# A change to a kernel

A Trainium2 kernel in Tile. Each change is traced through the code before it is run; then its result is given, and at the end why.

## The inputs

From the reference program:

~~~python
D_MODEL = 1024
BATCH = 1
SEQ = 512
DEPTH = 1
D_CONV = D_MODEL
CONV_WIDTH = 3
MLA_HEADS = 8
QK_NOPE = 128
QK_ROPE = 64
V_HEAD = 128
Q_LORA = 256
KV_LORA = 128
ROPE_THETA = 10000.0
Q_BLOCK = 128
MEM_LEN = 256
MEM_HEADS = 4
MEM_HEAD_DIM = D_MODEL // MEM_HEADS
N_EXPERTS = 16
EXPERT_FF = 1024
CAPACITY_FACTOR = 2
EPS = 1e-6
IN_COLS = 3 * D_CONV + Q_LORA + KV_LORA + QK_ROPE + 2 * D_MODEL
kernel_name = "hybrid_conv_mla_ec_moe_encoder"
_drawn_inputs = setup_inputs
def setup_inputs(seed: int = 0) -> dict:
    key = jax.random.key(seed)
    ks = jax.random.split(key, 32)
    def w(k, shape, fan_in):
        return jax.random.normal(k, shape, jnp.float32) * fan_in ** -0.5
    def g(k, shape):
        return 1.0 + 0.02 * jax.random.normal(k, shape, jnp.float32)
    def bias(k, shape):
        return 0.02 * jax.random.normal(k, shape, jnp.float32)
    L = DEPTH
    return {
        "x": jax.random.normal(ks[0], (BATCH, SEQ, D_MODEL), jnp.float32),
        "mem": jax.random.normal(ks[1], (BATCH, MEM_LEN, D_MODEL), jnp.float32),
        "norm_mix_g": g(ks[2], (L, D_MODEL)),
        "w_in": w(ks[3], (L, D_MODEL, IN_COLS), D_MODEL),
        "conv_w": w(ks[4], (L, CONV_WIDTH, D_CONV), CONV_WIDTH),
        "conv_b": bias(ks[5], (L, D_CONV)),
        "w_conv_out": w(ks[6], (L, D_CONV, D_MODEL), D_CONV),
        "q_norm_g": g(ks[7], (L, Q_LORA)),
        "w_uq": w(ks[8], (L, Q_LORA, MLA_HEADS * (QK_NOPE + QK_ROPE)), Q_LORA),
        "kv_norm_g": g(ks[9], (L, KV_LORA)),
        "w_ukv": w(ks[10], (L, KV_LORA, MLA_HEADS * (QK_NOPE + V_HEAD)), KV_LORA),
        "w_mla_out": w(ks[11], (L, MLA_HEADS * V_HEAD, D_MODEL), MLA_HEADS * V_HEAD),
        "b_gate": bias(ks[12], (L, 2 * D_MODEL)),
        "w_mix_out": w(ks[13], (L, D_MODEL, D_MODEL), D_MODEL),
        "norm_mem_g": g(ks[14], (L, D_MODEL)),
        "norm_memkv_g": g(ks[15], (L, D_MODEL)),
        "w_mem_q": w(ks[16], (L, D_MODEL, MEM_HEADS * MEM_HEAD_DIM), D_MODEL),
        "w_mem_kv": w(ks[17], (L, D_MODEL, 2 * MEM_HEADS * MEM_HEAD_DIM), D_MODEL),
        "w_mem_out": w(ks[18], (L, MEM_HEADS * MEM_HEAD_DIM, D_MODEL), MEM_HEADS * MEM_HEAD_DIM),
        "norm_moe_g": g(ks[19], (L, D_MODEL)),
        "w_router": w(ks[20], (L, D_MODEL, N_EXPERTS), D_MODEL),
        "w_exp_gate": w(ks[21], (L, N_EXPERTS, D_MODEL, EXPERT_FF), D_MODEL),
        "w_exp_up": w(ks[22], (L, N_EXPERTS, D_MODEL, EXPERT_FF), D_MODEL),
        "w_exp_down": w(ks[23], (L, N_EXPERTS, EXPERT_FF, D_MODEL), EXPERT_FF),
        "norm_final_g": g(ks[24], (D_MODEL,)),
    }
def setup_inputs(seed=0):
    import zlib
    import numpy as np
    out = dict(_drawn_inputs(seed))
    spreads = {}
    factors = {'conv_b': 4.179,
     'q_norm_g': 8.0,
     'kv_norm_g': 8.0,
     'b_gate': 8.0,
     'norm_mem_g': 8.0,
     'norm_memkv_g': 8.0,
     'norm_moe_g': 4.159,
     'norm_final_g': 2.852}
    for name, (base, spread) in spreads.items():
        noise = np.random.default_rng([zlib.crc32(name.encode()), seed]).standard_normal(out[name].shape)
        drawn = base * np.exp(spread * noise) if base else spread * noise
        out[name] = __import__('jax').numpy.asarray(drawn.astype(out[name].dtype))
    for name, factor in factors.items():
        out[name] = (out[name] * factor).astype(out[name].dtype)
    return out
~~~

## The kernel

This version passes the check below. Parts that the changes do not touch are left out, as marked.

~~~python
import numpy as np
from collections import deque
from contextlib import ExitStack
from itertools import chain
import concourse.bass as bass
import concourse.tile as tile
from concourse import mybir
from concourse._compat import with_exitstack
FT = mybir.dt.float32
FR = mybir.dt.float32r
AF = mybir.ActivationFunctionType
OP = mybir.AluOpType
AX = mybir.AxisListType
T, D = 512, 1024
KT = 8
NT = 4
H, DN, DR, DV = 8, 128, 64, 128
QL, KL = 256, 128
M, MH = 256, 4
E, F, C = 16, 1024, 64
EPS = 1e-6
SLOT = 2048
NSLOT = 22
SPLIT_AHEAD = 2
MEM_RESERVE, RES_MM, RES_X = 30, 30, 3
WARM = 15
S_GMIX, S_CW, S_CB, S_QG, S_KVG, S_BG = 0, 8, 32, 40, 42, 43
S_GMEM, S_GMKV, S_GMOE, S_WR, S_ID, S_IOTA = 59, 67, 75, 83, 83 + KT * E, 83 + KT * E + 128
S_N = S_IOTA + C
ENTRIES = ([("cq", 0), ("cq", 1), ("ckv", 0), ("kr", 0)]
# ... lines 31 to 40 left out
ENTRY_INDEX = {e: i for i, e in enumerate(ENTRIES)}
NCHUNK = (len(ENTRIES) + 1) // 2
PAIR_CHUNKS = 24
NXCHUNK = E // 2 * PAIR_CHUNKS
@with_exitstack
def layer_kernel(ctx: ExitStack, tc: tile.TileContext, x, mem, small, rope, dense, experts, gfin, out):
    nc = tc.nc
    V, A, PE = nc.vector, nc.scalar, nc.tensor
    cst = ctx.enter_context(tc.tile_pool(name="cst", bufs=1))
    scrp = ctx.enter_context(tc.tile_pool(name="scr", bufs=8))
    minip = ctx.enter_context(tc.tile_pool(name="mini", bufs=3))
    slotp = ctx.enter_context(tc.tile_pool(name="slots", bufs=1))
    psp = ctx.enter_context(tc.tile_pool(name="ps", bufs=1, space=bass.MemoryType.PSUM))
    ctx.enter_context(tc.manual_schedule())
    uid = [0]
    def nm(s):
        uid[0] += 1
        return f"{s}_{uid[0]}"
    free_slots, free_banks = deque(range(NSLOT)), deque(range(8))
    class Slot:
        def __init__(self, dt, name):
            assert free_slots, f"no slot for {name}"
            self.i = free_slots.popleft()
            self.t = slotp.tile([128, SLOT], dt, name=nm(name), tag=f"slot{self.i}")
        def v(self, pat, **kw):
            return self.t.rearrange("p (" + pat + ") -> p " + pat, **kw)
        def free(self):
            free_slots.append(self.i)
    class Bank:
        def __init__(self, name="bank"):
            assert free_banks, "no bank"
            self.i = free_banks.popleft()
            self.t = psp.tile([128, 512], FT, name=nm(name), tag=f"bank{self.i}")
        def free(self):
            free_banks.append(self.i)
    def scr(dt=FT, name="scr"):
        return scrp.tile([128, 512], dt, name=nm(name), tag="scr")
    def mini(dt, name):
        return minip.tile([128, 1024], dt, name=nm(name), tag="mini")
    def cs(shape, dt=FT, name="c"):
        return cst.tile(shape, dt, name=nm(name))
    def f32(ap):
        return ap.bitcast(FT)
    def split(src, hi, lo):
        A.copy(hi, src)
        V.tensor_tensor(lo, src, f32(hi), op=OP.subtract)
    def split_scaled(src, by, hi, lo):
        A.activation(hi, src, AF.Copy, scale=by)
        V.scalar_tensor_tensor(lo, src, by, f32(hi), op0=OP.mult, op1=OP.subtract)
    raw, ent = {}, {}
    st = {"chunk": 0, "split": 0, "xchunk": 0}
    xraw = deque()
    def load_dense(upto):
        while st["chunk"] < min(upto, NCHUNK):
            s = Slot(FT, "raw")
            nc.sync.dma_start(s.t, dense[st["chunk"]])
            raw[st["chunk"]] = s
            st["chunk"] += 1
    def prep(upto, ahead=2, pieces=1):
        upto = min(upto, len(ENTRIES))
        load_dense((upto + 1) // 2 + ahead)
        while st["split"] < upto:
# ... lines 103 to 112 left out
            if i % 2 == 1 or i == len(ENTRIES) - 1:
                raw.pop(i // 2).free()
    def load_experts(reserve):
        while st["xchunk"] < NXCHUNK and len(free_slots) > reserve:
            s = Slot(FT, "xw")
            i = st["xchunk"]
            if i < NXCHUNK - 2:
                nc.sync.dma_start(s.t, experts[i])
            elif i == NXCHUNK - 1:
                for c in range(0, SLOT, 1024):
                    for j, t in ((i - 1, xraw[-1]), (i, s)):
                        nc.sync.dma_start(t.t[:, c:c + 1024], experts[j][:, c:c + 1024])
            xraw.append(s)
            st["xchunk"] += 1
    class Entry:
        def __init__(self, name, i, ahead=SPLIT_AHEAD):
            self.i = ENTRY_INDEX[(name, i)]
            prep(self.i + 1 + ahead)
            self.s = ent.pop(self.i)
            v = self.s.v("s c", s=2)
            self.hi, self.lo = v[:, 0], v[:, 1]
        def free(self):
            self.s.free()
    class Mac:
        def __init__(self, o, n):
            self.o, self.n, self.k = o, n, 0
        def one(self, lhsT, rhs):
            PE.matmul(self.o, lhsT, rhs, start=self.k == 0, stop=self.k == self.n - 1)
            self.k += 1
        def three(self, l, r):
            self.one(l[0], r[0])
            self.one(l[0], r[1])
            self.one(l[1], r[0])
    class Proj:
        def __init__(self, name, i, act, n=512):
            self.e, self.act, self.n = Entry(name, i), act, n
            self.b = Bank(name)
            self.m = Mac(self.b.t[:, 0:n], 3 * KT)
        def run(self, k0, k1):
            for k in range(k0, k1):
                w = slice(k * 128, k * 128 + 128)
                self.m.three((self.e.hi[:, w], self.e.lo[:, w]), self.act[k])
            if k1 == KT:
                self.e.free()
            return self.b
    def proj(name, i, act, n=512):
        return Proj(name, i, act, n).run(0, KT)
    def tiny(n=1, name="tiny"):
        return cst.tile([128, n], FT, name=nm(name), tag=f"tiny{n}", bufs=8)
    def col(o):
        return sm[:, o:o + 1]
# ... lines 164 to 171 left out
    ident = sm[:, S_ID:S_ID + 128]
# ... lines 173 to 180 left out
    def load_table(func):
        A.activation(table, eps, func)
    load_table(AF.Sqrt)
    one = cs([128, 1], name="one")
    V.memset(one, 1.0)
    ones = one.to_broadcast([128, 128])
    def keep_warm(b, n):
        for _ in range(n):
            PE.matmul(b.t, ones, one.to_broadcast([128, 512]), start=True, stop=True)
    pads = []
    for i in range(2):
# ... lines 192 to 194 left out
        pads.append(p)
    def rstd_parts(ss, width, n=1):
        m, r, t = tiny(n), tiny(n), tiny(n)
        A.activation(r, ss, AF.Sqrt, bias=eps, scale=1.0 / width)
        V.tensor_scalar(m, ss, 1.0 / width, EPS, op0=OP.mult, op1=OP.add)
        V.reciprocal(r, r)
        if n == 1:
            V.tensor_scalar(t, m, r, r, op0=OP.mult, op1=OP.mult)
        else:
            V.tensor_tensor(t, m, r, op=OP.mult)
            V.tensor_tensor(t, t, r, op=OP.mult)
        V.tensor_scalar(t, t, -0.5, 1.5, op0=OP.mult, op1=OP.add)
        return r, t
    def rstd(ss, width, n=1, out=None):
        r, t = rstd_parts(ss, width, n)
        out = tiny(n) if out is None else out
        V.tensor_tensor(out, r, t, op=OP.mult)
        return out
    def sq_act(src, acc):
        A.activation(scr(name="junk"), src, AF.Square, accum_out=acc)
    def sq_dve(src, acc):
        V.scalar_tensor_tensor(scr(name="junk"), src, 1.0, src, op0=OP.mult, op1=OP.mult, accum_out=acc)
    def evac_scaled(b, n, gj, hi, lo):
        A.activation(hi, b.t[:, :n], AF.Identity, scale=gj)
        V.scalar_tensor_tensor(lo, b.t[:, :n], gj, f32(hi), op0=OP.mult, op1=OP.subtract)
        b.free()
    def transpose_scaled(rows, g, dst):
        for j in range(KT):
            b = Bank("tr")
            for a, r in enumerate(rows):
                PE.transpose(b.t[:, a * 128:(a + 1) * 128], r[:, j * 128:(j + 1) * 128], ident)
            evac_scaled(b, len(rows) * 128, col(g + j), *dst[j])
            yield j
    def act_slots(n, name):
        ss = [Slot(FR, name) for _ in range(n // 2)]
        vs = [s.v("k s t", k=2, s=2) for s in ss]
        return ss, [(vs[k // 2][:, k % 2, 0], vs[k // 2][:, k % 2, 1]) for k in range(n)]
# ... lines 232 to 236 left out
        sa = tiny()
# ... lines 238 to 245 left out
        V.tensor_scalar(ht[a], xt[a], r, t, op0=OP.mult, op1=OP.mult)
# ... lines 247 to 265 left out
    def square(b):
        q = scr(name="sq")
        A.activation(q, b.t, AF.Square)
        return q
# ... lines 270 to 286 left out
    def latent_sums():
        b1, b2 = Bank("ssq"), Bank("sskv")
        PE.matmul(b1.t, ones, q0, start=True, stop=False)
        PE.matmul(b1.t, ones, q1, start=False, stop=True)
        PE.matmul(b2.t, ones, q2, start=True, stop=True)
        return b1, b2
# ... lines 293 to 299 left out
        V.tensor_tensor(t, m, r, op=OP.mult)
        V.tensor_tensor(t, t, r, op=OP.mult)
        yield
        V.tensor_scalar(t, t, -0.5, 1.5, op0=OP.mult, op1=OP.add)
        V.tensor_tensor(r, r, t, op=OP.mult)
# ... lines 305 to 342 left out
        A.activation(g, b.t, AF.Sigmoid, bias=col(S_BG + i))
        b.free()
        b = proj("co", i, yT)
        V.tensor_tensor(mc[i], b.t, g, op=OP.mult)
# ... lines 347 to 355 left out
        A.activation(gm[i], b.t, AF.Sigmoid, bias=col(S_BG + KT + i))
# ... lines 357 to 364 left out
    def evac_late(f, b, *args):
        def g():
            f(b.t, *args)
            b.free()
        late.append(g)
    def flush():
        for g in late:
            g()
        late.clear()
# ... lines 374 to 389 left out
    scale = float((DN + DR) ** -0.5)
    def head_k(h):
        s = Slot(FR, "qk")
        w = s.v("q s t", q=2, s=2)
        heads[h] = (s, (w[:, 0, 0], w[:, 0, 1]), (w[:, 1, 0], w[:, 1, 1]))
        b = Bank("kn")
        c = slice(h * 128, h * 128 + 128)
        Mac(b.t, 3).three((e_uk.hi[:, c], e_uk.lo[:, c]), ckvT)
        evac_late(split, b, *heads[h][2])
        if h == H - 1:
            e_uk.free()
    def uq_mac(e, o, part):
        m = Mac(o, 6)
        for k in range(2):
            c = slice(part * 256 + k * 128, part * 256 + k * 128 + 128)
            m.three((e.hi[:, c], e.lo[:, c]), cqT[k])
    def head_q(h):
        e = uq[h // 2]
        b = Bank("qn")
        uq_mac(e, b.t, h % 2)
        evac_late(split_scaled, b, scale, *heads[h][1])
        if h % 2 == 1:
            uq.pop(h // 2).free()
    def pair_rope(hp):
# ... lines 414 to 416 left out
        yield
        sw, r = scr(name="sw"), scr(name="rot")
        for o in range(0, 128, 64):
            A.copy(sw[o:o + 32], b.t[o + 32:o + 64])
            A.copy(sw[o + 32:o + 64], b.t[o:o + 32])
            if o == 0:
                yield
        V.tensor_tensor(r, b.t, cosT, op=OP.mult)
        b.free()
        yield
        V.tensor_tensor(sw, sw, sinT, op=OP.mult)
        V.tensor_tensor(r, r, sw, op=OP.add)
        yield
        w = mini(FR, "qr")
        qrope[2 * hp], qrope[2 * hp + 1] = w[:, 0:512], w[:, 512:1024]
        for q in range(2):
            o = qrope[2 * hp + q]
            i, j = slice(q * 64, q * 64 + 64), slice(64 - q * 64, 128 - q * 64)
            split_scaled(r[i], scale, o[i], o[j])
    o_s, oT = [], {}
    S, ST, P, PT = {}, {}, {}, {}
    def scores(u):
        h, qt = divmod(u, NT)
        b = S[u] = Bank("sc")
        m = Mac(b.t, 5)
        qs = slice(qt * 128, qt * 128 + 128)
        q, k = heads[h][1], heads[h][2]
        m.three((q[0][:, qs], q[1][:, qs]), k)
        rr = slice((h % 2) * 64, (h % 2) * 64 + 64)
        m.one(qrope[h][:, qs], krT[0])
        m.one(qrope[h][rr, qs], krT[1][rr])
        if qt == NT - 1:
            heads[h][0].free()
    def smax(u):
        s4 = ST[u] = tiny(4)
        V.tensor_reduce(s4[:, 0:1], S[u].t, axis=AX.X, op=OP.max, negate=True)
    def sexp(u):
        s4, b = ST[u], S.pop(u)
        P[u] = scr(name="p")
        A.activation(P[u], b.t, AF.Exp, bias=s4[:, 0:1], accum_out=s4[:, 1:2])
        b.free()
    def srecip(u):
        V.reciprocal(ST[u][:, 2:3], ST[u][:, 1:2])
    def snorm(u):
        A.activation(P[u], P[u], AF.Copy, scale=ST.pop(u)[:, 2:3])
    TB = {}
    def ptrans(u):
        p = P.pop(u)
        b = TB[u] = Bank("pt")
        for kt in range(NT):
            PE.transpose(b.t[:, kt * 128:(kt + 1) * 128], p[:, kt * 128:(kt + 1) * 128], ident)
    def pevac(u, part):
        half, i = divmod(u, 2)
        if part == 0 and i == 0:
            s = Slot(FR, "pt")
            PT[half] = (s, s.v("s k q", s=2, k=NT))
        src = TB[u].t.rearrange("p (k q) -> p k q", k=NT)
        hi, lo = (PT[half][1][:, x, :, i * 128:(i + 1) * 128] for x in range(2))
        if part == 0:
            A.copy(hi, src)
        else:
            V.tensor_tensor(lo, src, f32(hi), op=OP.subtract)
            TB.pop(u).free()
    def pv(half):
        h, hf = divmod(half, 2)
        if hf == 0 and h % 2 == 0:
            s = Slot(FR, "o")
            o_s.append(s)
            w = s.v("k s t", k=2, s=2)
            for k in range(2):
                oT[h + k] = (w[:, k, 0], w[:, k, 1])
        s, w = PT.pop(half)
        b = Bank("pv")
        m = Mac(b.t[:, 0:256], 3 * NT)
        c = slice(h % 4 * DV, h % 4 * DV + DV)
        for kt in range(NT):
            m.three((vv[h // 4][kt][0][:, c], vv[h // 4][kt][1][:, c]), (w[:, 0, kt], w[:, 1, kt]))
        s.free()
        if h % 4 == 3 and hf == 1:
            for s in v_s[h // 4]:
                s.free()
        qs = slice(hf * 256, hf * 256 + 256)
        hi, lo = oT[h]
        evac_late(lambda t: split(t[:, 0:256], hi[:, qs], lo[:, qs]), b)
# ... lines 501 to 515 left out
    NU = H * NT
# ... lines 517 to 519 left out
    for u in range(NU + 5):
        h, qt = divmod(u, NT)
        if ok(u - 1):
            smax(u - 1)
# ... lines 524 to 528 left out
        flush()
        if rg is not None:
            if next(rg, 0) == 0:
                rg = None
        if ok(u):
            if qt == 1 and h % 2 == 0 and h + 2 < H:
                uq[h // 2 + 1] = Entry("uq", h // 2 + 1, ahead=0)
            if h == H - 1 and qt < 2:
                prep(ENTRY_INDEX["mo", qt] + 1, ahead=1)
        if ok(u - 1):
# ... lines 539 to 543 left out
        if ok(u - 3):
            ptrans(u - 3)
        if ok(u) and h + 1 < H:
            if qt == 0:
                head_k(h + 1)
            if qt == 1:
                head_q(h + 1)
            if qt == 2 and h % 2 == 0 and h + 2 < H:
                rg = pair_rope(h // 2 + 1)
                next(rg)
# ... lines 554 to 563 left out
        if u == NU + 3:
            mo[1].run(3, 6)
        if u >= 6 and u % 2 == 0:
            pv((u - 6) // 2)
    flush()
    mo[0].run(6, 7)
    mo[1].run(6, 7)
    for s in [lat, lat2]:
        s.free()
    load_table(AF.Sqrt)
    xs = [Slot(FT, "x") for _ in range(2)]
    xt = [xs[a // 2].v("a d", a=2)[:, a % 2] for a in range(NT)]
    for a in range(NT):
        nc.sync.dma_start(xt[a], xv[:, a])
    mx_s, mxT = [], []
    for i in range(KT):
        if i % 2 == 0:
            s = Slot(FR, "mx")
            mx_s.append(s)
            w = s.v("k s t", k=2, s=2)
# ... lines 584 to 588 left out
        elif i < 3:
            b = mo[i].run(7, 8)
        else:
            b = proj("mo", i, oT)
        t0, t1 = scr(), scr()
        V.tensor_tensor(t0, b.t, gm[i], op=OP.mult)
        b.free()
        V.tensor_tensor(t1, t0, mc[i], op=OP.add)
        split(t1, *mxT[i])
        if i == 3:
# ... lines 599 to 602 left out
    for s in o_s:
        s.free()
    me_s = Slot(FT, "mem")
    me = me_s.v("a d", a=2)
    nc.sync.dma_start(me, mem.rearrange("(a p) d -> p a d", p=128))
    for a in range(2):
        q, sa = tiny(2), tiny()
        for n in range(2):
            sq_act(me[:, a, n * 512:(n + 1) * 512], q[:, n:n + 1])
        V.tensor_tensor(sa, q[:, 0:1], q[:, 1:2], op=OP.add)
        V.tensor_scalar(me[:, a], me[:, a], rstd(sa, D), None, op0=OP.mult)
    mT_s = [Slot(FR, "mT") for _ in range(2)]
    mTv = [s.v("k s t", k=4, s=2) for s in mT_s]
    mT = [(mTv[k // 4][:, k % 4, 0], mTv[k // 4][:, k % 4, 1]) for k in range(KT)]
    class Rows:
        def __init__(self, name, n, src, nt):
            self.name, self.n, self.src = name, n, src
            self.banks = [Bank(name) for _ in range(nt)]
            self.macs = [Mac(b.t, 3 * KT) for b in self.banks]
            self.e = {}
        def entry(self, kp):
            self.e[kp] = Entry(self.name, self.n * 4 + kp)
        def part(self, kp, rows):
            e = self.e[kp]
            for kk in range(2):
                c = slice(kk * 512, kk * 512 + 512)
                hi, lo = self.src[kp * 2 + kk]
                for a in rows:
                    ts = slice(a * 128, a * 128 + 128)
                    self.macs[a].three((hi[:, ts], lo[:, ts]), (e.hi[:, c], e.lo[:, c]))
        def step(self, kp):
            self.entry(kp)
            self.part(kp, range(len(self.banks)))
            self.e.pop(kp).free()
        def done(self, f):
            for a, b in enumerate(self.banks):
                f(a, b)
                b.free()
    ss1 = cs([128, NT, 2], name="ss1")
    def add_x(n):
        def f(a, b):
            c = slice(n * 512, n * 512 + 512)
            V.tensor_tensor(xt[a][:, c], b.t, xt[a][:, c], op=OP.add)
            sq_act(xt[a][:, c], ss1[:, a, n:n + 1])
        return f
    r_ = Rows("mix", 0, mxT, NT)
    for kp in range(4):
        r_.step(kp)
    r_.done(add_x(0))
    for _ in transpose_scaled([me[:, 0], me[:, 1]], S_GMKV, mT):
        pass
    me_s.free()
    r_ = Rows("mix", 1, mxT, NT)
    for kp in range(4):
        r_.step(kp)
    prep(ENTRY_INDEX["mk", 3], ahead=2)
    r_.done(add_x(1))
    for s in mx_s:
        s.free()
    hs = [Slot(FT, "hs") for _ in range(2)]
    ht = [hs[a // 2].v("a d", a=2)[:, a % 2] for a in range(NT)]
    hm_s, hmT = act_slots(KT, "hm")
    mk_s = [Slot(FR, "mk") for _ in range(2)]
    mkv = [s.v("k s t", k=4, s=2) for s in mk_s]
    mk = [(mkv[i // 4][:, i % 4, 0], mkv[i // 4][:, i % 4, 1]) for i in range(KT)]
    def mem_key(i):
        b = proj("mk", i, mT, n=M)
        split(b.t[:, 0:M], *mk[i])
        b.free()
    mem_key(0)
    sa = tiny(NT)
    V.tensor_tensor(sa, ss1[:, :, 0], ss1[:, :, 1], op=OP.add)
    r1 = rstd(sa, D, NT)
    for a in range(NT):
        if a % 2:
            A.activation(ht[a], xt[a], AF.Identity, scale=r1[:, a:a + 1])
        else:
            V.tensor_scalar(ht[a], xt[a], r1[:, a:a + 1], None, op0=OP.mult)
    load_table(AF.Exp)
    tr = transpose_scaled(ht, S_GMEM, hmT)
    for i in range(1, KT):
        mem_key(i)
        if i >= 3:
            next(tr)
    mv_s = [Slot(FR, "mv") for _ in range(2)]
    mvv = [s.v("s c", s=2) for s in mv_s]
    for n in range(2):
        r_ = Rows("mv", n, mT, 2)
        c = slice(n * 512, n * 512 + 512)
        for kp in range(4):
            r_.step(kp)
            if n == 0:
                next(tr, None)
# ... lines 696 to 703 left out
    MS, MST, MP, MPT = {}, {}, {}, {}
    def mem_q(i):
        h, c = divmod(i, 2)
        if c == 0:
            s = Slot(FR, "mq")
            w = s.v("k s t", k=2, s=2)
            mq[h] = (s, [(w[:, k, 0], w[:, k, 1]) for k in range(2)])
        b = proj("mq", i, hmT)
        split(b.t, *mq[h][1][c])
        b.free()
    def mem_scores(u):
        h, qp = divmod(u, 2)
        b = MS[u] = Bank("ms")
        for q in range(2):
            m = Mac(b.t[:, q * M:(q + 1) * M], 6)
            qs = slice(qp * 256 + q * 128, qp * 256 + q * 128 + 128)
            for k in range(2):
                hi, lo = mq[h][1][k]
                m.three((hi[:, qs], lo[:, qs]), mk[h * 2 + k])
        if qp == 1:
            mq.pop(h)[0].free()
    def mem_softmax(u):
        b = MS.pop(u)
        s8 = tiny(8).rearrange("p (s q) -> p s q", q=2)
        V.tensor_reduce(s8[:, 0], b.t.rearrange("p (q k) -> p q k", q=2), axis=AX.X, op=OP.max)
        V.tensor_scalar(s8[:, 1], s8[:, 0], -mscale, None, op0=OP.mult)
        p = MP[u] = scr(name="mp")
        for q in range(2):
            A.activation(p[:, q * M:(q + 1) * M], b.t[:, q * M:(q + 1) * M], AF.Exp,
                         bias=s8[:, 1, q:q + 1], scale=mscale, accum_out=s8[:, 2, q:q + 1])
        b.free()
        V.reciprocal(s8[:, 3], s8[:, 2])
        for q in range(2):
            V.tensor_scalar(p[:, q * M:(q + 1) * M], p[:, q * M:(q + 1) * M], s8[:, 3, q:q + 1], None,
                            op0=OP.mult)
    mpt_s = [Slot(FR, "mpt") for _ in range(2)]
    def mem_ptrans(u):
        p = MP.pop(u)
        w = mpt_s[u % 4 // 2].v("u s k q", u=2, s=2, k=2)[:, u % 2]
        b = Bank("mpt")
        for q in range(2):
            for kt in range(2):
                PE.transpose(b.t[:, kt * 256 + q * 128:kt * 256 + q * 128 + 128],
                             p[:, q * M + kt * 128:q * M + kt * 128 + 128], ident)
        split(b.t.rearrange("p (k q) -> p k q", k=2), w[:, 0], w[:, 1])
        b.free()
        MPT[u] = w
    def mem_pv(u):
        h, qp = divmod(u, 2)
        if qp == 0:
            s = Slot(FR, "mo")
            mo_s.append(s)
            w = s.v("k s t", k=2, s=2)
            moT.extend((w[:, k, 0], w[:, k, 1]) for k in range(2))
        w = MPT.pop(u)
        b = Bank("mpv")
        for dv in range(2):
            m = Mac(b.t[:, dv * 256:(dv + 1) * 256], 6)
            c = slice(h * 256 + dv * 128, h * 256 + dv * 128 + 128)
            for kt in range(2):
                m.three((mvv[kt][:, 0, c], mvv[kt][:, 1, c]), (w[:, 0, kt], w[:, 1, kt]))
        qs = slice(qp * 256, qp * 256 + 256)
        for dv in range(2):
            hi, lo = moT[h * 2 + dv]
# ... lines 768 to 771 left out
    NMU = MH * 2
    for u in range(NMU + 2):
# ... lines 774 to 788 left out
        if u >= 2:
            mem_pv(u - 2)
        load_experts(MEM_RESERVE)
    r_.step(3)
    for s in mk_s + mv_s + mpt_s:
        s.free()
    load_table(AF.Sqrt)
    ss2 = cs([128, NT, 2], name="ss2")
    wrg = sm[:, S_WR:S_WR + KT * E].rearrange("p (k e) -> p k e", k=KT)
    V.tensor_tensor(wrg, wrg, sm[:, S_GMOE:S_GMOE + KT, None].to_broadcast([128, KT, E]), op=OP.mult)
    r2 = cs([128, NT], name="r2")
    aff = cs([128, NT, E], name="aff")
    rs = cs([128, NT, 4], name="rs")
    bl = [None] * NT
    def add_x2(n, a, b):
        c = slice(n * 512, n * 512 + 512)
        V.tensor_tensor(xt[a][:, c], b.t, xt[a][:, c], op=OP.add)
        sq_act(xt[a][:, c], ss2[:, a, n:n + 1])
    def xtrans(n, a, eng):
        b = Bank("xT")
        for j in range(4):
            k = n * 4 + j
            PE.transpose(b.t[:, j * 128:(j + 1) * 128], xt[a][:, k * 128:(k + 1) * 128], ident)
        d = xT_s[n].v("k t", k=4)[:, :, a * 128:(a + 1) * 128]
        s = b.t.rearrange("p (k t) -> p k t", k=4)
        if eng is A:
            A.copy(d, s)
        else:
            V.tensor_copy(d, s)
        b.free()
    def logits(a, k0=0, k1=KT):
        if k0 == 0:
            bl[a] = Bank("logits")
        b = bl[a]
        for k in range(k0, k1):
            PE.matmul(b.t[:, 0:E], xT_s[k // 4].v("k t", k=4)[:, k % 4, a * 128:(a + 1) * 128], wrg[:, k],
                      start=k == 0, stop=k == KT - 1)
    def norm2(a):
        sa = tiny()
        V.tensor_tensor(sa, ss2[:, a, 0:1], ss2[:, a, 1:2], op=OP.add)
        rstd(sa, D, out=r2[:, a:a + 1])
    def lmax(a):
        V.tensor_reduce(rs[:, a, 0:1], bl[a].t[:, 0:E], axis=AX.X, op=OP.max)
        V.tensor_scalar(rs[:, a, 1:2], rs[:, a, 0:1], r2[:, a:a + 1], -1.0, op0=OP.mult, op1=OP.mult)
    def lexp(a):
        A.activation(aff[:, a], bl[a].t[:, 0:E], AF.Exp, bias=rs[:, a, 1:2], scale=r2[:, a:a + 1],
                     accum_out=rs[:, a, 2:3])
        bl[a].free()
        V.reciprocal(rs[:, a, 3:4], rs[:, a, 2:3])
        V.tensor_scalar(aff[:, a], aff[:, a], rs[:, a, 3:4], None, op0=OP.mult)
    r_.done(lambda a, b: add_x2(0, a, b))
    r_ = Rows("mm", 1, moT, NT)
    xT_s = [Slot(FT, "xT") for _ in range(2)]
    for kp in range(4):
        r_.entry(kp)
    load_experts(RES_MM)
    for a in range(NT):
        r_.part(0, [a])
# ... lines 847 to 853 left out
        if a == 0:
            xtrans(0, 2, A)
            xtrans(0, 3, A)
        else:
            logits(a - 1)
        r_.part(3, [a])
# ... lines 860 to 867 left out
    for s in mo_s:
        s.free()
    load_experts(0)
    a = NT - 1
    logits(a, 0, 4)
# ... lines 873 to 876 left out
    lmax(a)
    ba = Bank("affT")
    cur = scr(name="cur")
    for a in range(NT):
        lexp(a)
        PE.transpose(ba.t[0:E, a * 128:(a + 1) * 128], aff[:, a], ident)
        if a == NT - 2:
            A.copy(cur[0:E, 0:a * 128 + 128], ba.t[0:E, 0:a * 128 + 128])
    V.tensor_copy(cur[0:E, 384:512], ba.t[0:E, 384:512])
    ba.free()
    for s in xT_s:
        s.free()
    load_experts(0)
    load_table(AF.Silu)
    b = Bank("warm")
    keep_warm(b, WARM)
    for r in range(C // 8):
        m8 = cst.tile([E, 8], FT, name=nm("m8"), tag="m8", bufs=2)
        V.max(m8, cur[0:E])
        V.match_replace(cur[0:E], m8, cur[0:E], -1.0)
    sel, cum, place = scr(), scr(), scr()
    V.tensor_scalar(sel[0:E], cur[0:E], 0.0, None, op0=OP.is_lt)
    V.tensor_tensor_scan(cum[0:E], sel[0:E], sel[0:E], 0.0, OP.add, OP.bypass)
    V.tensor_tensor(place[0:E], sel[0:E], cum[0:E], op=OP.mult)
    bp = Bank("place")
    for a in range(NT):
        PE.transpose(bp.t[:, a * E:(a + 1) * E], place[0:E, a * 128:(a + 1) * 128], ident[0:E, 0:E])
    plT = cs([128, NT, E], name="plT")
    V.tensor_copy(plT, bp.t[:, 0:NT * E].rearrange("p (a e) -> p a e", a=NT))
    bp.free()
    keep_warm(b, 3)
    b.free()
    iota = sm[:, S_IOTA:S_IOTA + C]
    XG, gcol, OHT = {}, {}, {}
    def gather(p, experts):
        w = scr(name="ohr").rearrange("p (a c) -> p a c", a=NT)
        for q in experts:
            for a in range(NT):
                V.tensor_scalar(w[:, a, q * C:(q + 1) * C], iota, plT[:, a, 2 * p + q:2 * p + q + 1],
                                r2[:, a:a + 1], op0=OP.is_equal, op1=OP.mult)
        if p not in XG:
            XG[p] = mini(FT, "xg").rearrange("p (k c) -> p k c", k=KT)
        c = slice(experts[0] * C, (experts[-1] + 1) * C)
        n = c.stop - c.start
        for k in range(KT):
            b = Bank("xg")
            for a in range(NT):
                PE.matmul(b.t[:, 0:n], xt[a][:, k * 128:(k + 1) * 128], w[:, a, c], start=a == 0, stop=a == NT - 1)
            V.tensor_scalar(XG[p][:, k, c], b.t[:, 0:n], col(S_GMOE + k), None, op0=OP.mult)
            b.free()
            yield
    def pair_prep(p):
        w = scr(name="oh").rearrange("p (a c) -> p a c", a=NT)
        V.tensor_tensor(w.rearrange("p a (e c) -> p a e c", e=2),
                        plT[:, :, 2 * p:2 * p + 2, None].to_broadcast([128, NT, 2, C]),
                        iota[:, None, None, :].to_broadcast([128, NT, 2, C]), op=OP.is_equal)
        b = Bank("gcol")
        for a in range(NT):
            PE.matmul(b.t[:, 0:2], w[:, a], aff[:, a, 2 * p:2 * p + 2], start=a == 0, stop=a == NT - 1)
        gcol[p] = tiny(name="gcol")
        V.tensor_copy(gcol[p][0:64], b.t[0:64, 0:1])
        V.tensor_copy(gcol[p][64:128], b.t[64:128, 1:2])
        b.free()
        b = Bank("oht")
        for a in range(NT):
            PE.transpose(b.t[:, a * 128:(a + 1) * 128], w[:, a], ident)
        OHT[p] = scr(FR, "oht")
        A.copy(OHT[p], b.t)
        b.free()
    gu_sb, aT = {}, {}
    def gu_half(e, n, mid=None, each=None):
        b = Bank("gu")
        p, q = divmod(e, 2)
        for kh in range(2):
            cg, cu = xraw.popleft(), xraw.popleft()
            wg, wu = cg.v("k f", k=4), cu.v("k f", k=4)
            for k in range(4):
                kk = kh * 4 + k
                if each is not None:
                    next(each, None)
                lt = XG[p][:, kk, q * C:(q + 1) * C]
                PE.matmul(b.t[0:64], lt, wg[:, k], start=kk == 0, stop=kk == KT - 1)
                PE.matmul(b.t[64:128], lt, wu[:, k], start=kk == 0, stop=kk == KT - 1)
            cg.free()
            cu.free()
            load_experts(RES_X)
            if kh == 0 and mid is not None:
                mid()
        s = scr(name="gu")
        A.copy(s, b.t)
        b.free()
        gu_sb[e, n] = s
    def act_half(e, n):
        s = gu_sb.pop((e, n))
        b = Bank("guT")
        for j in range(4):
            PE.transpose(b.t[:, j * 128:(j + 1) * 128], s[:, j * 128:(j + 1) * 128], ident)
        w = b.t.rearrange("p (j s c) -> p j s c", j=4, s=2)
        if n == 0:
            aT[e] = scr(name="aT").rearrange("p (k c) -> p k c", k=KT)
        sg = scr(name="sg")[:, 0:256].rearrange("p (j c) -> p j c", j=4)
        A.activation(sg, w[:, :, 0], AF.Silu)
        V.tensor_tensor(aT[e][:, n * 4:n * 4 + 4], w[:, :, 1], sg, op=OP.mult)
        b.free()
    def down(p, mid=None, then=None):
        b = [Bank("y0"), Bank("y1")]
        for kp in range(4):
            cs_ = [xraw.popleft(), xraw.popleft()]
            if kp == 1 and mid is not None:
                mid()
            if kp in (1, 2) and then is not None:
                then(kp)
            for kk in range(2):
                k = kp * 2 + kk
                for n in range(2):
                    for q in range(2):
                        w = cs_[q].v("k d", k=2)
                        PE.matmul(b[n].t[q * 64:q * 64 + 64], aT[2 * p + q][:, k],
                                  w[:, kk, n * 512:(n + 1) * 512], start=k == 0, stop=k == KT - 1)
            for c in cs_:
                c.free()
            load_experts(RES_X)
        ys = Slot(FR, "y")
        yv = ys.v("n s d", n=2, s=2)
        for n in range(2):
            A.activation(yv[:, n, 0], b[n].t, AF.Identity, scale=gcol[p])
            V.scalar_tensor_tensor(yv[:, n, 1], b[n].t, gcol[p], f32(yv[:, n, 0]), op0=OP.mult, op1=OP.subtract)
            b[n].free()
        return ys, yv
    acc_s, acc = [], []
    def combine(p, ys, yv):
        if p == 0:
            acc_s.extend(Slot(FT, "acc") for _ in range(2))
            acc.extend(acc_s[a // 2].v("a d", a=2)[:, a % 2] for a in range(NT))
        for a in range(NT):
            for n in range(2):
                b = Bank("cb")
                for s in range(2):
                    PE.matmul(b.t, OHT[p][:, a * 128:(a + 1) * 128], yv[:, n, s], start=s == 0, stop=s == 1)
                c = slice(n * 512, (n + 1) * 512)
                V.tensor_tensor(acc[a][:, c], b.t, (acc if p else xt)[a][:, c], op=OP.add)
                b.free()
        ys.free()
    NP = E // 2
    gat = gather(0, [0, 1])
    for _ in range(2):
        next(gat)
    pend = None
    fin = {}
    for p in range(NP):
        last = p == NP - 1
        for q in range(2):
            e = 2 * p + q
            gu_half(e, 0, mid=(lambda: act_half(e - 1, 1)) if q else None,
                    each=gat if p == 0 and q == 0 else None)
            if q == 0:
                pair_prep(p)
                if pend is not None:
                    combine(*pend)
                    pend = None
                if last:
                    for s in xs:
                        s.free()
                    gf = Slot(FT, "gf")
                    nc.sync.dma_start(gf.t[:, 0:D], bass.AP(tensor=gfin.tensor, offset=gfin.offset,
                                                            ap=[[0, 128], [1, D]]))
            gu_half(e, 1, mid=lambda: act_half(e, 0))
            if q == 1 and not last:
                for _ in gather(p + 1, [0, 1]):
                    pass
        def mid():
            act_half(2 * p + 1, 1)
            if last:
                load_table(AF.Sqrt)
        def preload(kp):
            for i in range(3 * kp - 3, 3 * kp):
                a, n = divmod(i, 2)
                b = fin[a, n] = Bank("fin")
                PE.matmul(b.t, ident, acc[a][:, n * 512:(n + 1) * 512], start=True, stop=False)
        ys, yv = down(p, mid=mid, then=preload if last else None)
        pend = (p, ys, yv)
    p = NP - 1
    ov = out.rearrange("(a p) d -> p a d", p=128)
    q = cs([128, NT, 2], name="ssf")
    def last_sum(a, n):
        c = slice(n * 512, (n + 1) * 512)
        new = (a, n) not in fin
        b = fin.setdefault((a, n), None) or Bank("fin")
        for s in range(2):
            PE.matmul(b.t, OHT[p][:, a * 128:(a + 1) * 128], yv[:, n, s], start=new and s == 0, stop=s == 1)
        fin[a, n] = b.t
        if new:
            V.tensor_tensor(acc[a][:, c], b.t, acc[a][:, c], op=OP.add)
            fin[a, n] = acc[a][:, c]
        sq_act(fin[a, n], q[:, a, n:n + 1])
    def last_norm(a):
        sa = tiny()
        V.tensor_tensor(sa, q[:, a, 0:1], q[:, a, 1:2], op=OP.add)
        r, t = rstd_parts(sa, D)
        o = tiny()
        V.tensor_tensor(o, r, t, op=OP.mult)
        return o
    def last_scale(a, r):
        for n in range(2):
            c = slice(n * 512, (n + 1) * 512)
            y = scr(name="out")
            V.scalar_tensor_tensor(y, fin[a, n], r, gf.t[:, c], op0=OP.mult, op1=OP.mult)
            nc.sync.dma_start(ov[:, a, c], y)
    last_sum(0, 0)
    last_sum(3, 0)
    last_sum(0, 1)
    last_sum(3, 1)
    last_sum(1, 0)
    last_sum(1, 1)
    r0 = last_norm(0)
    last_sum(2, 0)
    last_sum(2, 1)
    last_scale(0, r0)
    r3 = last_norm(3)
    last_scale(3, r3)
    r1 = last_norm(1)
    last_scale(1, r1)
    r2_ = last_norm(2)
    last_scale(2, r2_)
def _colmajor(w):
    k, n = w.shape
    return w.reshape(k // 128, 128, n // 128, 128).transpose(2, 1, 0, 3).reshape(n // 128, 128, k)
def _rowpairs(w):
    return w.reshape(4, 2, 128, 2, 512).transpose(3, 0, 2, 1, 4).reshape(8, 128, 1024)
def _dense(i):
    w_in = i["w_in"][0]
    o = np.cumsum([0, D, D, D, QL, KL, DR, 2 * D])
    part = {n: w_in[:, o[k]:o[k + 1]] for k, n in enumerate(("xc", "gb", "gc", "cq", "ckv", "kr", "gl"))}
    kr = part.pop("kr")
    part["kr"] = np.concatenate([kr, kr[:, 32:], kr[:, :32]], 1)
    gl = part.pop("gl")
    part["gcv"], part["gml"] = gl[:, :D], gl[:, D:]
    part["co"], part["mo"] = i["w_conv_out"][0], i["w_mla_out"][0]
    part["mk"], part["mq"] = i["w_mem_kv"][0][:, :D], i["w_mem_q"][0]
    ent = {}
    for n, w in part.items():
        for c, a in enumerate(_colmajor(w)):
            ent[n, c] = a
    for n, w in (("mix", i["w_mix_out"][0]), ("mv", i["w_mem_kv"][0][:, D:]), ("mm", i["w_mem_out"][0])):
        for c, a in enumerate(_rowpairs(w)):
            ent[n, c] = a
    ukv = i["w_ukv"][0].reshape(KL, H, 2, 128)
    ent["uk", 0] = ukv[:, :, 0].reshape(KL, H * 128)
    ent["uv", 0] = ukv[:, :, 1].reshape(KL, H * 128)
    uq = i["w_uq"][0].reshape(2, 128, H, DN + DR)
    for p in range(H // 2):
        a, b = uq[:, :, 2 * p], uq[:, :, 2 * p + 1]
        ra, rb = a[..., DN:], b[..., DN:]
        parts = [a[..., :DN], b[..., :DN], np.concatenate([ra, rb], -1)]
        ent["uq", p] = np.zeros((128, 1024), np.float32)
        ent["uq", p][:, :768] = np.stack(parts, 0).transpose(2, 0, 1, 3).reshape(128, 768)
    out = np.zeros((NCHUNK, 128, 2, 1024), np.float32)
    for k, e in enumerate(ENTRIES):
        out[k // 2, :, k % 2] = ent[e]
    return out.reshape(NCHUNK, 128, SLOT)
def _experts(i):
    gu = np.stack([i["w_exp_gate"][0], i["w_exp_up"][0]], 1)
    gu = gu.reshape(E, 2, 2, 4, 128, 2, 512).transpose(0, 5, 2, 1, 4, 3, 6)
    dn = i["w_exp_down"][0].reshape(E // 2, 2, 4, 2, 128, D).transpose(0, 2, 1, 4, 3, 5)
    out = np.empty((E // 2, PAIR_CHUNKS, 128, SLOT), np.float32)
    out[:, :16] = gu.reshape(E // 2, 16, 128, SLOT)
    out[:, 16:] = dn.reshape(E // 2, 8, 128, SLOT)
    return out.reshape(NXCHUNK, 128, SLOT)
def _small(i):
    s = np.zeros((128, S_N), np.float32)
    def put(o, v):
        v = v.reshape(-1, 128).T
        s[:, o:o + v.shape[1]] = v
    put(S_GMIX, i["norm_mix_g"][0])
    put(S_CW, i["conv_w"][0])
    put(S_CB, i["conv_b"][0])
    put(S_QG, i["q_norm_g"][0])
    put(S_KVG, i["kv_norm_g"][0])
    put(S_BG, i["b_gate"][0])
    put(S_GMEM, i["norm_mem_g"][0])
    put(S_GMKV, i["norm_memkv_g"][0])
    put(S_GMOE, i["norm_moe_g"][0])
    s[:, S_WR:S_WR + KT * E] = i["w_router"][0].reshape(KT, 128, E).transpose(1, 0, 2).reshape(128, KT * E)
    s[:, S_ID:S_ID + 128] = np.eye(128)
    s[:, S_IOTA:] = np.arange(1, C + 1)
    return s
def _rope():
    ex = np.arange(0, DR, 2, dtype=np.float32) / np.float32(DR)
    inv = np.float32(1.0) / (10000.0 ** ex.astype(np.float64)).astype(np.float32)
    ang = (np.arange(T, dtype=np.float32)[:, None] * inv[None, :]).T
    c, s = np.cos(ang), np.sin(ang)
    return np.concatenate([np.concatenate([c, c, c, c], 0), np.concatenate([-s, s, -s, s], 0)], 1).astype(np.float32)
def kernel(**inputs):
    import concourse.bacc as _bacc
    from concourse.bass_utils import run_bass_kernel_spmd as _run
    i = {n: np.asarray(a) for n, a in inputs.items()}
    laid = {"x": i["x"][0], "mem": i["mem"][0], "small": _small(i), "rope": _rope(), "dense": _dense(i),
            "experts": _experts(i), "gfin": i["norm_final_g"]}
    nc = _bacc.Bacc("TRN2", target_bir_lowering=False, num_devices=1)
    arrays, args = {}, []
    for name, a in laid.items():
        a = np.ascontiguousarray(a)
        arrays[f"in_{name}_dram"] = a
        args.append(nc.dram_tensor(f"in_{name}_dram", a.shape, mybir.dt.from_np(a.dtype), kind="ExternalInput").ap())
    args.append(nc.dram_tensor("out_0_dram", (T, D), FT, kind="ExternalOutput").ap())
    with tile.TileContext(nc) as tc:
        layer_kernel(tc, *args)
    r = _run(nc, [arrays], core_ids=[0])
    return r.results[0]["out_0_dram"].reshape(1, T, D)
~~~

## The check

Each version is built for the chip and then run in the instruction-level simulator with its race detector on. The run must end, and the outputs must be finite and agree with the reference within bounds. A version can fail by a data race, a semaphore race, a deadlock, NaN or inf, wrong values, a read of memory that it has not written, or a refusal by the build. The simulator fills memory that was never written with NaN and refuses most reads of bytes that still belong to an earlier tile. Tile gives a tile its slot at its first write; tiles of one tag take their slots in the order in which the code first writes them, while other ready work may be reordered; a deadlock over slots is found when the kernel is built. The race detector takes semaphore waits and drains, with what follows from them, as order. Queue order serves between TensorE's matmuls and transposes, except in the row-tile case below; on another engine it does not order a compute instruction's write after an earlier compute instruction's read, whatever the distance. It also counts as data races, when nothing orders them, two engines on one PSUM bank and 32-partition quadrant, reads included; two matmuls from different row tiles of one tiling mode into one bank and quadrant; and two Pool instructions in which different Q7 cores both read or both write the same 16 partitions, the cores being counted from each operand's start partition. A wait on an engine's compute instruction covers its earlier compute instructions. Most reads of SBUF or PSUM bytes last written under another tensor's name are refused, padding included.

## Change 1, to the kernel above

~~~diff
--- before.py
+++ after.py
@@ -979,29 +979,28 @@
         V.tensor_tensor(aT[e][:, n * 4:n * 4 + 4], w[:, :, 1], sg, op=OP.mult)
         b.free()
     def down(p, mid=None, then=None):
-        b = [Bank("y0"), Bank("y1")]
-        for kp in range(4):
-            cs_ = [xraw.popleft(), xraw.popleft()]
-            if kp == 1 and mid is not None:
-                mid()
-            if kp in (1, 2) and then is not None:
-                then(kp)
-            for kk in range(2):
-                k = kp * 2 + kk
-                for n in range(2):
-                    for q in range(2):
-                        w = cs_[q].v("k d", k=2)
-                        PE.matmul(b[n].t[q * 64:q * 64 + 64], aT[2 * p + q][:, k],
-                                  w[:, kk, n * 512:(n + 1) * 512], start=k == 0, stop=k == KT - 1)
-            for c in cs_:
-                c.free()
-            load_experts(RES_X)
         ys = Slot(FR, "y")
         yv = ys.v("n s d", n=2, s=2)
         for n in range(2):
-            A.activation(yv[:, n, 0], b[n].t, AF.Identity, scale=gcol[p])
-            V.scalar_tensor_tensor(yv[:, n, 1], b[n].t, gcol[p], f32(yv[:, n, 0]), op0=OP.mult, op1=OP.subtract)
-            b[n].free()
+            b = Bank(f"y{n}")
+            for kh in range(2):
+                cs_ = [xraw.popleft(), xraw.popleft()]
+                if (n, kh) == (0, 1) and mid is not None:
+                    mid()
+                for kk in range(4):
+                    if then is not None:
+                        then(n, kh * 4 + kk, yv)
+                    k = kh * 4 + kk
+                    for q in range(2):
+                        w = cs_[q].v("k d", k=4)
+                        PE.matmul(b.t[q * 64:q * 64 + 64], aT[2 * p + q][:, k], w[:, kk],
+                                  start=k == 0, stop=k == KT - 1)
+                for c in cs_:
+                    c.free()
+                load_experts(RES_X)
+            A.activation(yv[:, n, 0], b.t, AF.Identity, scale=gcol[p])
+            V.scalar_tensor_tensor(yv[:, n, 1], b.t, gcol[p], f32(yv[:, n, 0]), op0=OP.mult, op1=OP.subtract)
+            b.free()
         return ys, yv
     acc_s, acc = [], []
     def combine(p, ys, yv):
@@ -1018,11 +1017,41 @@
                 b.free()
         ys.free()
     NP = E // 2
+    FP = NP - 1
+    ov = out.rearrange("(a p) d -> p a d", p=128)
+    sf = cs([128, NT, 4], name="ssf")
+    fin = {}
+    def spread_gain(n):
+        b = Bank("gf")
+        PE.matmul(b.t, ones[0:1], gf[0:1, D + n * 512:D + n * 512 + 512], start=True, stop=True)
+        A.copy(gf[:, n * 512:n * 512 + 512], b.t)
+        b.free()
+    def last_mm(b, a, yv, n, s, start):
+        PE.matmul(b.t, OHT[FP][:, a * 128:(a + 1) * 128], yv[:, n, s], start=start, stop=s == 1)
+    def tail_half0(a, yv):
+        b = Bank("fin")
+        for s in range(2):
+            last_mm(b, a, yv, 0, s, s == 0)
+        x = acc[a][:, 0:512]
+        V.tensor_tensor(x, b.t, x, op=OP.add)
+        b.free()
+        sq_act(x, sf[:, a, 0:1])
+        V.tensor_tensor(x, x, gf[:, 0:512], op=OP.mult)
+        V.tensor_scalar(sf[:, a, 1:2], sf[:, a, 0:1], 1.0 / D, EPS, op0=OP.mult, op1=OP.add)
+    def preload(a):
+        fin[a] = Bank("fin")
+        PE.matmul(fin[a].t, ident, acc[a][:, 512:1024], start=True, stop=False)
+    def tail(n, k, yv):
+        if n == 0 and k in (4, 5, 6, 7):
+            preload(k - 4)
+        if n == 1 and k in (0, 1):
+            spread_gain(k)
+        if n == 1 and k in (2, 3, 4, 5):
+            tail_half0(k - 2, yv)
     gat = gather(0, [0, 1])
     for _ in range(2):
         next(gat)
     pend = None
-    fin = {}
     for p in range(NP):
         last = p == NP - 1
         for q in range(2):
@@ -1037,9 +1066,8 @@
                 if last:
                     for s in xs:
                         s.free()
-                    gf = Slot(FT, "gf")
-                    nc.sync.dma_start(gf.t[:, 0:D], bass.AP(tensor=gfin.tensor, offset=gfin.offset,
-                                                            ap=[[0, 128], [1, D]]))
+                    gf = Slot(FT, "gf").t
+                    nc.sync.dma_start(gf[0:1, D:2 * D], gfin[None])
             gu_half(e, 1, mid=lambda: act_half(e, 0))
             if q == 1 and not last:
                 for _ in gather(p + 1, [0, 1]):
@@ -1048,56 +1076,38 @@
             act_half(2 * p + 1, 1)
             if last:
                 load_table(AF.Sqrt)
-        def preload(kp):
-            for i in range(3 * kp - 3, 3 * kp):
-                a, n = divmod(i, 2)
-                b = fin[a, n] = Bank("fin")
-                PE.matmul(b.t, ident, acc[a][:, n * 512:(n + 1) * 512], start=True, stop=False)
-        ys, yv = down(p, mid=mid, then=preload if last else None)
-        pend = (p, ys, yv)
-    p = NP - 1
-    ov = out.rearrange("(a p) d -> p a d", p=128)
-    q = cs([128, NT, 2], name="ssf")
-    def last_sum(a, n):
-        c = slice(n * 512, (n + 1) * 512)
-        new = (a, n) not in fin
-        b = fin.setdefault((a, n), None) or Bank("fin")
-        for s in range(2):
-            PE.matmul(b.t, OHT[p][:, a * 128:(a + 1) * 128], yv[:, n, s], start=new and s == 0, stop=s == 1)
-        fin[a, n] = b.t
-        if new:
-            V.tensor_tensor(acc[a][:, c], b.t, acc[a][:, c], op=OP.add)
-            fin[a, n] = acc[a][:, c]
-        sq_act(fin[a, n], q[:, a, n:n + 1])
+        pend = (p, *down(p, mid=mid, then=tail if last else None))
+    yv = pend[2]
+    for s in range(2):
+        for a in range(NT):
+            last_mm(fin[a], a, yv, 1, s, False)
+    rt = {}
     def last_norm(a):
-        sa = tiny()
-        V.tensor_tensor(sa, q[:, a, 0:1], q[:, a, 1:2], op=OP.add)
-        r, t = rstd_parts(sa, D)
-        o = tiny()
-        V.tensor_tensor(o, r, t, op=OP.mult)
-        return o
-    def last_scale(a, r):
-        for n in range(2):
-            c = slice(n * 512, (n + 1) * 512)
-            y = scr(name="out")
-            V.scalar_tensor_tensor(y, fin[a, n], r, gf.t[:, c], op0=OP.mult, op1=OP.mult)
-            nc.sync.dma_start(ov[:, a, c], y)
-    last_sum(0, 0)
-    last_sum(3, 0)
-    last_sum(0, 1)
-    last_sum(3, 1)
-    last_sum(1, 0)
-    last_sum(1, 1)
-    r0 = last_norm(0)
-    last_sum(2, 0)
-    last_sum(2, 1)
-    last_scale(0, r0)
-    r3 = last_norm(3)
-    last_scale(3, r3)
-    r1 = last_norm(1)
-    last_scale(1, r1)
-    r2_ = last_norm(2)
-    last_scale(2, r2_)
+        m, r, t = tiny(), tiny(), tiny()
+        A.activation(r, sf[:, a, 2:3], AF.Sqrt, bias=sf[:, a, 1:2], scale=1.0 / D)
+        V.scalar_tensor_tensor(m, sf[:, a, 2:3], 1.0 / D, sf[:, a, 1:2], op0=OP.mult, op1=OP.add)
+        V.reciprocal(r, r)
+        V.tensor_scalar(t, m, r, r, op0=OP.mult, op1=OP.mult)
+        V.tensor_scalar(t, t, -0.5, 1.5, op0=OP.mult, op1=OP.add)
+        V.tensor_tensor(r, r, t, op=OP.mult)
+        rt[a] = r
+    def last_scale(a):
+        o = mini(FT, "out")
+        A.activation(o[:, 0:512], acc[a][:, 0:512], AF.Copy, scale=rt[a])
+        V.scalar_tensor_tensor(o[:, 512:1024], fin[a].t, rt[a], gf[:, 512:1024], op0=OP.mult, op1=OP.mult)
+        nc.sync.dma_start(ov[:, a], o)
+    sq_act(fin[0].t, sf[:, 0, 2:3])
+    sq_dve(fin[1].t, sf[:, 1, 2:3])
+    last_norm(0)
+    sq_act(fin[2].t, sf[:, 2, 2:3])
+    last_norm(1)
+    last_scale(0)
+    sq_dve(fin[3].t, sf[:, 3, 2:3])
+    last_norm(2)
+    last_scale(1)
+    last_norm(3)
+    last_scale(2)
+    last_scale(3)
 def _colmajor(w):
     k, n = w.shape
     return w.reshape(k // 128, 128, n // 128, 128).transpose(2, 1, 0, 3).reshape(n // 128, 128, k)
@@ -1137,7 +1147,7 @@
 def _experts(i):
     gu = np.stack([i["w_exp_gate"][0], i["w_exp_up"][0]], 1)
     gu = gu.reshape(E, 2, 2, 4, 128, 2, 512).transpose(0, 5, 2, 1, 4, 3, 6)
-    dn = i["w_exp_down"][0].reshape(E // 2, 2, 4, 2, 128, D).transpose(0, 2, 1, 4, 3, 5)
+    dn = i["w_exp_down"][0].reshape(E // 2, 2, 2, 4, 128, 2, 512).transpose(0, 5, 2, 1, 4, 3, 6)
     out = np.empty((E // 2, PAIR_CHUNKS, 128, SLOT), np.float32)
     out[:, :16] = gu.reshape(E // 2, 16, 128, SLOT)
     out[:, 16:] = dn.reshape(E // 2, 8, 128, SLOT)
~~~

### Trace

1. The hunks, in order.
 - `down`: `ys` is taken first. Bank `y{n}` is taken once per n and chunks are viewed `k d` with k=4. `mid` runs at (n,kh)=(0,1), and `then(n, k, yv)` runs at each k.
 - New helpers: `sf` [128,4,4], `fin`, `spread_gain`, `last_mm`, `tail_half0`, `preload`, `tail`. They touch banks `gf` and `fin`, `acc`, the gf slot and scr junk.
 - The gf load becomes one row, `gf[0:1, D:2 * D]`.
 - The end: `last_mm` on `fin[a]`, a new `last_norm`, `last_scale` with `mini` outputs, and squares by `sq_act` and `sq_dve`.
 - `_experts`: the down weights are laid out anew.

2. Weight layout. `reshape(E // 2, 2, 2, 4, 128, 2, 512)` has axes pair, q, kh, k, partition, n, column. The transpose gives pair, n, kh, q, partition, k, column: 2·2·2 = 8 chunks of [128, 4·512]. `down` pops two for (0,0), then (0,1), (1,0), (1,1), with `cs_[q]` in q order and `w[:, kk]` 512 wide. k = kh·4+kk runs 0 to 7 over rows k·128, which matches. Chunks 190 and 191 are still popped together, after both entered `xraw`.

3. Slots. Does taking `ys` early run out? `load_experts(RES_X)` stops at 3 free, so `ys` leaves 2. The first two chunks of `down` then return 2, giving 4, and one load brings it to 3. In pair 1, `combine` takes two acc slots while 3 are free and returns ys. No assert fires. The old tenant of the ys slot has all its reads earlier in the code than the first write of ys at the end of n=0.

4. Banks in the last pair. n=0: y0 is 1. guT is taken and freed in `mid`. `preload` at k=4,5,6,7 takes 4, total 5. After `b.free()`, n=1: y1 makes 5 again, and `spread_gain` or `tail_half0` makes 6 for a moment. The limit of 8 holds.

5. Accumulation groups. `preload` uses `start=True` in its own bank. Nothing else writes that bank before `last_mm(fin[a], a, yv, 1, s, False)`, with `stop=s == 1`. On trn2 the clear by a first matmul covers only its own bank and quadrants, so the four open groups do not disturb each other or y1. `b.t[0:64]` and `b.t[64:128]` fall in different quadrants.

6. scr, 8 buffers. Does `sq_act` junk inside `down` wait on `aT`, which is read until k=7 of n=1? Live across it are OHT[7], aT[14] and aT[15]; four junk tiles make seven. Strict rotation would also have failed before: from OHT[7], the eighth scr tile after it is gu(15,1), while OHT[7] lives to the end in the passing code. Slots therefore come from those released, and enough are.

7. tiny, 8 buffers. The tail makes m, r, t four times, 12 tiles. The ninth to twelfth follow `last_scale(0)` or `last_scale(1)`. rt[0] has its last read before `last_norm(2)`, and rt[1] before `last_norm(3)`. Even a rotating reuse waits only on earlier instructions. mini: four `out` tiles over three buffers; the fourth waits for an earlier out DMA or takes an XG buffer long finished.

8. The gain. The DMA fills row 0, elements 1024 to 2047. `spread_gain` reads `gf[0:1, D + n * 512:...]` with K=1 against ones [1,128], and A writes `gf[:, n*512...]`, disjoint from the row. It runs at (1,0) and (1,1); `gf[:, 0:512]` is first read at (1,2) by `tail_half0`, and 512:1024 in `last_scale`. Every byte read is written under gf.

9. Arithmetic of half 0. x = b + acc, its square sum goes to column 0, then x is multiplied by the gain, and column 1 = ss/D + EPS. `yv[:, 0]` was written at the end of n=0. In `last_norm` the bias column 1 plus ss1/D gives the full mean plus EPS, and the refinement matches `rstd_parts`. `AF.Copy` with a tile as scale appears in `snorm`. Column 3 is never read.

10. Space. Slots 22·8192 = 180224, scr 16384, mini 12288: 208896 of about 212992. The cst pool cannot be totalled, since its tiles are partly in left-out lines. `sf` takes 64 bytes where `ssf` took 32, so growth is 32 bytes.

11. Operands of the final squares. `sq_act(fin[0].t, ...)` has one PSUM input on ScalarE, which is legal. `sq_dve(fin[1].t, sf[:, 1, 2:3])` expands to `V.scalar_tensor_tensor(scr(name="junk"), src, 1.0, src, ...)`. Here `src` is `fin[1].t`, a `Bank` tile from `psp`, and it is both in0 and in1. Is one tensor given twice one input? The instruction carries two tensor operands, and each is a stream. The Trainium skill's PSUM page allows a VectorE instruction at most one tensor input from PSUM; given two, the chip reads the second as zeros and reports no error. The exceptions, pointer scalars and the match-value pairs, do not cover this one.

12. Does another line save it? No copy to SBUF stands between. `sq_dve(fin[3].t, ...)` repeats it. No printed Vector line of the old kernel has two PSUM tensors: the old tail used `sq_act` for PSUM, and `square(b)` uses A.

13. What follows if it runs as the chip does: src·0 gives `sf[:, 1, 2:3]` = 0, so token tiles 1 and 3 lose half 1 from their mean square and come out roughly √2 too large. That would be finite and wrong. A build that enforces operand rules stops sooner, at the instruction itself.

14. Remaining place: PSUM neighbours. V reads `fin[1].t` while A reads `fin[0].t` and `fin[2].t`, all different banks. Within one bank, PE, then the square, then the scaling are data-ordered.

15. Weighing. Layout, slots, banks, groups and gain close. The one fault is the Vector square with two PSUM tensor inputs, certain on every schedule. It breaks a hardware operand rule, so the forecast is a refusal by the build; wrong values in token tiles 1 and 3 is the second possibility, should nothing check it.

Verdict before the run: the build refuses it (chance of passing: 10 in 100).

### Result

The version was refused by the build.

~~~text
AssertionError: scalar_tensor_tensor: in0 and in1 cannot both be in PSUM; an instruction reads at most one non-scalar input from PSUM (copy one to SBUF first)
  line 1193, in kernel: layer_kernel(tc, *args)
  line 1100, in layer_kernel: sq_dve(fin[1].t, sf[:, 1, 2:3])
  line 216, in sq_dve: V.scalar_tensor_tensor(scr(name="junk"), src, 1.0, src, op0=OP.mult, op1=OP.mult, accum_out=acc)
~~~

## Trying a fix

Steps 11 and 12 found this: line 1100, `sq_dve(fin[1].t, sf[:, 1, 2:3])`, puts one bank in both in0 and in1 at line 216, and `sq_dve(fin[3].t, ...)` repeats it. One PSUM input is needed, which `sq_act` supplies without a copy.

~~~diff
--- before.py
+++ after.py
@@ -1098,10 +1098,10 @@
         nc.sync.dma_start(ov[:, a], o)
     sq_act(fin[0].t, sf[:, 0, 2:3])
-    sq_dve(fin[1].t, sf[:, 1, 2:3])
+    sq_act(fin[1].t, sf[:, 1, 2:3])
     last_norm(0)
     sq_act(fin[2].t, sf[:, 2, 2:3])
     last_norm(1)
     last_scale(0)
-    sq_dve(fin[3].t, sf[:, 3, 2:3])
+    sq_act(fin[3].t, sf[:, 3, 2:3])
     last_norm(2)
     last_scale(1)
~~~

Each final square becomes a ScalarE `Square` with one PSUM input and the same sum into column 2, as the old tail did. No tile, bank or byte is added: the junk tiles remain four in the same order. What could still show is a fault hidden behind line 1100, such as the `mini` outputs, the one-row gain matmul or the cst total. The traced counts close for the first two, so passing is likely. Chance of passing: 88 in 100.

The patched version passed the check.

The run confirms that the version builds and that its outputs agree with the reference; the patched version was not run on a chip. The patch cures the fault and adds no wait of its own. It gives up VectorE's share of the four final squares. "as the old tail did" holds for `sq_act` on PSUM only: that tail summed into `q[:, a, n:n + 1]`, not column 2. A copy to SBUF before `sq_dve` would also serve.

## Why change 1 failed

A VectorE instruction reads at most one non-scalar input from PSUM, and naming one tile twice is no exception. The limit is in the message and on the Trainium skill's PSUM page. Before the change, the tail squared its sums with `sq_act(fin[a, n], ...)`, an activation with one tensor input, so a PSUM source was allowed there; `sq_dve` itself stood unchanged.

On a chip. The build refuses this version, so no program exists and nothing reaches a chip.

The trace in hindsight. The forecast was right, and step 11 decided it, with step 12 closing the way out. The result settles the doubt left open in step 15: the builder does enforce the limit, so the wrong values worked out in step 13 were never produced. The refusal left open the inference in step 6 about how scr buffers are reused and the cst total of step 10. The patched version passed, so the space sufficed and no deadlock over slots arose.

To carry over. When a change hands a PSUM tile to a helper that was written for SBUF data, expand the helper and count its tensor inputs on VectorE: a square written as a product of `src` with itself has two, and at most one may be in PSUM.
